# Vector engine step order and reciprocal placement in the attention score, transpose and value phases

A Trainium2 kernel in raw Bass, reviewed for correctness before it was run.

## The reference

~~~python
import jax
import jax.numpy as jnp
from jax import lax
import numpy as np
D_MODEL = 1024
BATCH = 1
SEQ = 512
DEPTH = 2
N_EVEN = (DEPTH + 1) // 2
N_ODD = DEPTH // 2
EPS = 1e-6
NEG_INF = -1e30
SG_HEADS = 4
SG_HEAD_DIM = D_MODEL // 8
SG_WIDTH = SG_HEADS * SG_HEAD_DIM
SG_CHUNK = 128
SC_HEADS = 4
SC_HEAD_DIM = D_MODEL // 8
SC_WIDTH = SC_HEADS * SC_HEAD_DIM
CONV_WIDTH = 3
EVEN_IN = 2 * SG_WIDTH + 3 * SC_WIDTH
EVEN_MIX = SG_WIDTH + SC_WIDTH
POOL_WINDOWS = (2, 4, 8, 16)
POOL_GROUPS = len(POOL_WINDOWS)
POOL_GROUP_DIM = D_MODEL // 16
POOL_WIDTH = POOL_GROUPS * POOL_GROUP_DIM
MLA_HEADS = 6
Q_LORA = 3 * D_MODEL // 8
KV_LORA = D_MODEL // 4
QK_NOPE = 128
QK_ROPE = 64
QK_DIM = QK_NOPE + QK_ROPE
V_DIM = 128
ROPE_THETA = 10000.0
Q_BLOCK = 128
ODD_IN = POOL_WIDTH + Q_LORA + KV_LORA + QK_ROPE
ODD_MIX = POOL_WIDTH + MLA_HEADS * V_DIM
D_FF = ((8 * D_MODEL + 3 * 256 - 1) // (3 * 256)) * 256
kernel_name = 'hybrid_sgu_conv_pool_mla_trunk'
def rms_norm(x, g):
    xf = x.astype(jnp.float32)
    y = xf * lax.rsqrt(jnp.mean(xf * xf, axis=-1, keepdims=True) + EPS)
    return (y * g.astype(jnp.float32)).astype(x.dtype)
def layer_norm(x, g):
    xf = x.astype(jnp.float32)
    mu = jnp.mean(xf, axis=-1, keepdims=True)
    xc = xf - mu
    y = xc * lax.rsqrt(jnp.mean(xc * xc, axis=-1, keepdims=True) + EPS)
    return (y * g.astype(jnp.float32)).astype(x.dtype)
def spatial_gating(u, v, ln_g, w_s, b_s):
    bsz, s, _ = v.shape
    n_chunks = s // SG_CHUNK
    v = layer_norm(v.reshape(bsz, s, SG_HEADS, SG_HEAD_DIM), ln_g.reshape(SG_HEADS, SG_HEAD_DIM))
    v = v.reshape(bsz, n_chunks, SG_CHUNK, SG_HEADS, SG_HEAD_DIM)
    causal = jnp.tril(jnp.ones((SG_CHUNK, SG_CHUNK), dtype=bool))
    w = jnp.where(causal[None], w_s, 0.0).astype(v.dtype)
    mixed = jnp.einsum('hts,bnshd->bnthd', w, v) + b_s.T.astype(v.dtype)[None, None, :, :, None]
    return u * mixed.reshape(bsz, s, SG_WIDTH)
def short_conv(b_gate, c_gate, h, conv_w):
    z = c_gate * h
    y = lax.conv_general_dilated(
        z, conv_w[:, None, :].astype(z.dtype), window_strides=(1,),
        padding=[(CONV_WIDTH - 1, 0)], dimension_numbers=('NWC', 'WIO', 'NWC'),
        feature_group_count=SC_WIDTH)
    return b_gate * y
def multiscale_pool(z, lin_w, scale):
    bsz, s, _ = z.shape
    zf = z.astype(jnp.float32)
    cs = jnp.pad(jnp.cumsum(zf, axis=1), ((0, 0), (1, 0), (0, 0)))
    t = jnp.arange(1, s + 1, dtype=jnp.float32)[None, :, None]
    groups = []
    for g, w in enumerate(POOL_WINDOWS):
        lo, hi = g * POOL_GROUP_DIM, (g + 1) * POOL_GROUP_DIM
        c = cs[..., lo:hi]
        lower = jnp.pad(c[:, :s + 1 - w], ((0, 0), (w - 1, 0), (0, 0)))
        mean = (c[:, 1:] - lower) / jnp.minimum(t, float(w))
        groups.append(mean - zf[..., lo:hi])
    pooled = jnp.stack(groups, axis=2).astype(z.dtype)
    out = jnp.einsum('bsgi,gio->bsgo', pooled, lin_w)
    return out.reshape(bsz, s, POOL_WIDTH) * scale
def rope_tables(positions):
    inv_freq = ROPE_THETA ** (-jnp.arange(0, QK_ROPE, 2, dtype=jnp.float32) / QK_ROPE)
    ang = positions.astype(jnp.float32)[..., None] * inv_freq
    return jnp.cos(ang), jnp.sin(ang)
def apply_rope(x, cos, sin):
    c = cos[:, :, None, :].astype(x.dtype)
    s = sin[:, :, None, :].astype(x.dtype)
    x1, x2 = jnp.split(x, 2, axis=-1)
    return jnp.concatenate([x1 * c - x2 * s, x2 * c + x1 * s], axis=-1)
def latent_attention(q_lat, kv_lat, k_rope, cos, sin, q_a_g, q_b, kv_a_g, kv_b, q_g, k_g):
    bsz, s, _ = q_lat.shape
    q = (rms_norm(q_lat, q_a_g) @ q_b).reshape(bsz, s, MLA_HEADS, QK_DIM)
    kv = (rms_norm(kv_lat, kv_a_g) @ kv_b).reshape(bsz, s, MLA_HEADS, QK_NOPE + V_DIM)
    k_nope, v = kv[..., :QK_NOPE], kv[..., QK_NOPE:]
    k = jnp.concatenate(
        [k_nope, jnp.broadcast_to(k_rope[:, :, None, :], (bsz, s, MLA_HEADS, QK_ROPE))], axis=-1)
    q = rms_norm(q, q_g)
    k = rms_norm(k, k_g)
    q = jnp.concatenate([q[..., :QK_NOPE], apply_rope(q[..., QK_NOPE:], cos, sin)], axis=-1)
    k = jnp.concatenate([k[..., :QK_NOPE], apply_rope(k[..., QK_NOPE:], cos, sin)], axis=-1)
    scale = QK_DIM ** -0.5
    outs = []
    for i in range(s // Q_BLOCK):
        q0, k_end = i * Q_BLOCK, (i + 1) * Q_BLOCK
        logits = jnp.einsum('bqhd,bkhd->bhqk', q[:, q0:k_end], k[:, :k_end]).astype(jnp.float32) * scale
        mask = (q0 + jnp.arange(Q_BLOCK))[:, None] >= jnp.arange(k_end)[None, :]
        p = jax.nn.softmax(jnp.where(mask, logits, NEG_INF), axis=-1).astype(v.dtype)
        outs.append(jnp.einsum('bhqk,bkhd->bqhd', p, v[:, :k_end]))
    return jnp.concatenate(outs, axis=1).reshape(bsz, s, MLA_HEADS * V_DIM)
def swiglu(h, w_gate, w_up, w_down):
    return (jax.nn.silu(h @ w_gate) * (h @ w_up)) @ w_down
def setup_inputs(seed: int = 0) -> dict:
    key = jax.random.key(seed)
    k = jax.random.split(key, 23)
    f32 = jnp.float32
    def nrm(kk, shape, fan_in):
        return jax.random.normal(kk, shape, f32) * (fan_in ** -0.5)
    def gain(kk, shape, noise=0.02):
        return 1.0 + noise * jax.random.normal(kk, shape, f32)
    x = jax.random.normal(k[0], (BATCH, SEQ, D_MODEL), f32)
    positions = (jnp.arange(SEQ, dtype=jnp.int32)[None, :]
                 + jax.random.randint(k[1], (BATCH, 1), 0, SEQ, dtype=jnp.int32))
    return {
        'x': x,
        'positions': positions,
        'mix_norm': gain(k[2], (DEPTH, D_MODEL)),
        'ffn_norm': gain(k[3], (DEPTH, D_MODEL)),
        'even_w_in': nrm(k[4], (N_EVEN, D_MODEL, EVEN_IN), D_MODEL),
        'sg_ln_g': gain(k[5], (N_EVEN, SG_WIDTH)),
        'sg_w_s': nrm(k[6], (N_EVEN, SG_HEADS, SG_CHUNK, SG_CHUNK), SG_CHUNK),
        'sg_b_s': gain(k[7], (N_EVEN, SG_HEADS, SG_CHUNK), 0.1),
        'sc_conv_w': nrm(k[8], (N_EVEN, CONV_WIDTH, SC_WIDTH), CONV_WIDTH),
        'even_w_out': nrm(k[9], (N_EVEN, EVEN_MIX, D_MODEL), EVEN_MIX),
        'odd_w_in': nrm(k[10], (N_ODD, D_MODEL, ODD_IN), D_MODEL),
        'pool_w': nrm(k[11], (N_ODD, POOL_GROUPS, POOL_GROUP_DIM, POOL_GROUP_DIM), POOL_GROUP_DIM),
        'pool_scale': gain(k[12], (N_ODD, POOL_WIDTH), 0.1),
        'q_a_norm': gain(k[13], (N_ODD, Q_LORA)),
        'q_b': nrm(k[14], (N_ODD, Q_LORA, MLA_HEADS * QK_DIM), Q_LORA),
        'kv_a_norm': gain(k[15], (N_ODD, KV_LORA)),
        'kv_b': nrm(k[16], (N_ODD, KV_LORA, MLA_HEADS * (QK_NOPE + V_DIM)), KV_LORA),
        'q_norm': gain(k[17], (N_ODD, QK_DIM)),
        'k_norm': gain(k[18], (N_ODD, QK_DIM)),
        'odd_w_out': nrm(k[19], (N_ODD, ODD_MIX, D_MODEL), ODD_MIX),
        'ffn_w_gate': nrm(k[20], (DEPTH, D_MODEL, D_FF), D_MODEL),
        'ffn_w_up': nrm(k[21], (DEPTH, D_MODEL, D_FF), D_MODEL),
        'ffn_w_down': nrm(k[22], (DEPTH, D_FF, D_MODEL), D_FF),
    }
def reference(x, positions, mix_norm, ffn_norm, even_w_in, sg_ln_g, sg_w_s, sg_b_s, sc_conv_w,
              even_w_out, odd_w_in, pool_w, pool_scale, q_a_norm, q_b, kv_a_norm, kv_b, q_norm,
              k_norm, odd_w_out, ffn_w_gate, ffn_w_up, ffn_w_down):
    cos, sin = rope_tables(positions)
    for layer in range(DEPTH):
        i = layer // 2
        h = rms_norm(x, mix_norm[layer])
        if layer % 2 == 0:
            proj = h @ even_w_in[i]
            u, v, b_gate, c_gate, hv = jnp.split(
                proj, [SG_WIDTH, 2 * SG_WIDTH, 2 * SG_WIDTH + SC_WIDTH, 2 * SG_WIDTH + 2 * SC_WIDTH], axis=-1)
            a_out = spatial_gating(jax.nn.gelu(u, approximate=False), jax.nn.gelu(v, approximate=False),
                                   sg_ln_g[i], sg_w_s[i], sg_b_s[i])
            b_out = short_conv(b_gate, c_gate, hv, sc_conv_w[i])
            x = x + jnp.concatenate([a_out, b_out], axis=-1) @ even_w_out[i]
        else:
            proj = h @ odd_w_in[i]
            z_pool, q_lat, kv_lat, k_rope = jnp.split(
                proj, [POOL_WIDTH, POOL_WIDTH + Q_LORA, POOL_WIDTH + Q_LORA + KV_LORA], axis=-1)
            c_out = multiscale_pool(z_pool, pool_w[i], pool_scale[i])
            d_out = latent_attention(q_lat, kv_lat, k_rope, cos, sin, q_a_norm[i], q_b[i],
                                     kv_a_norm[i], kv_b[i], q_norm[i], k_norm[i])
            x = x + jnp.concatenate([c_out, d_out], axis=-1) @ odd_w_out[i]
        h = rms_norm(x, ffn_norm[layer])
        x = x + swiglu(h, ffn_w_gate[layer], ffn_w_up[layer], ffn_w_down[layer])
    return x
_drawn_inputs = setup_inputs
def setup_inputs(seed=0):
    import zlib
    import numpy as np
    out = dict(_drawn_inputs(seed))
    spreads = {}
    factors = {'ffn_norm': 3.616,
     'sg_ln_g': 8.0,
     'q_a_norm': 8.0,
     'kv_a_norm': 8.0,
     'q_norm': 8.0,
     'k_norm': 8.0,
     'pool_scale': 8.0}
    for name, (base, spread) in spreads.items():
        noise = np.random.default_rng([zlib.crc32(name.encode()), seed]).standard_normal(out[name].shape)
        drawn = base * np.exp(spread * noise) if base else spread * noise
        out[name] = jnp.asarray(drawn.astype(out[name].dtype))
    for name, factor in factors.items():
        out[name] = (out[name] * factor).astype(out[name].dtype)
    return out
~~~

## The kernel before

This version passed the check below.

Parts that the change does not touch are left out, as marked.

~~~python
from contextlib import ExitStack
import concourse.bass as bass
from concourse import mybir
F32 = mybir.dt.float32
F32R = mybir.dt.float32r
BF16 = mybir.dt.bfloat16
I32 = mybir.dt.int32
ACT = mybir.ActivationFunctionType
ALU = mybir.AluOpType
AX = mybir.AxisListType
P = 128
T = 512
TT = T // P
D = 1024
KC = D // P
EPS = 1e-6
NEG = -2.0 ** 100
FF = 2816
HC = FF // P // 2
HEADS = 6
PAIRS = HEADS // 2
QK = 192
QC, KVC = 3, 2
SM_SCALE = QK ** -0.5
U_EIN, U_EOUT, U_F0 = 0, 10, 14
U_OIN, U_PAIR, U_OOUT, U_F1 = 52, 56, 59, 63
N_UNITS = 101
HALF_UNITS = HC + KC
H_EIN, H_EOUT, H_F0, H_OIN, H_OOUT, H_F1 = 0, 8, 12, 34, 38, 42
WARM_UP = 12
W_UNIT = 2 * KC * P
W_DOWN = HC * P
W_LAST_IN = KC * 2 * P
W_PAIR = QC * 3 * P + KVC * 2 * P + KVC * 2 * P
SLOT = max(W_UNIT, W_PAIR)
C_MIX, C_FFN, C_CONV, C_PSCALE, C_LAT, C_QG, C_QGR, C_KG, C_KGR, C_INVF, C_POOLW, C_POOLFIX, N_COLS = (
    0, 16, 32, 44, 46, 51, 52, 53, 54, 55, 56, 58, 90)
S_RV, S_SUM, S_MEAN, S_VAR, S_VR, S_LAT, S_RQ2, S_Q, S_SF, S_MX, S_NB, S_RS, S_RI, S_EPS, N_SMALL = (
    0, 4, 20, 36, 52, 68, 76, 80, 88, 96, 104, 112, 120, 128, 132)
EVEN_ORDER = [("c", 0), ("h", 0), ("b", 0), ("c", 1), ("h", 1), ("b", 1),
              ("c", 2), ("h", 2), ("b", 2), ("c", 3), ("h", 3), ("b", 3)]
PROJ = ["q0", "k0", "k1", "q1", "qr", "s0", "s1", "v0", "v1", "qs"]
FIRST = [("P", o, 0) for o in range(7)] + [("F", 0, 0), ("P", 7, 0), ("P", 8, 0), ("P", 9, 0), ("G", 0, 0), ("Q", 0, 0)]
SCORES = [("S", 0, 0), ("S", 0, 1), ("S", 0, 2), ("S", 0, 3), ("S", 1, 0), ("T", 0, 0), ("E", 0, 0), ("S", 1, 1),
          ("T", 0, 1), ("E", 1, 0), ("S", 1, 2), ("T", 0, 2), ("S", 1, 3), ("T", 0, 3)]
VALUES = [("P", 0, 1), ("O", 0, 0), ("V", 0, 0), ("T", 1, 0), ("P", 1, 1), ("O", 1, 0), ("T", 1, 1), ("P", 2, 1),
          ("T", 1, 2), ("P", 3, 1), ("T", 1, 3), ("P", 4, 1), ("P", 5, 1), ("P", 6, 1), ("F", 0, 1), ("V", 1, 0),
          ("P", 7, 1), ("P", 8, 1), ("P", 9, 1), ("G", 0, 1), ("Q", 0, 1)]
def pair_steps():
    steps = [(w, a, 0, 0) for w, a, _ in FIRST]
    for p in range(PAIRS):
        steps += [(w, a, i, p) for w, a, i in SCORES]
        for w, a, i in VALUES:
            if w in "PFGQ":
                if p + 1 < PAIRS:
                    steps.append((w, a, 0, p + 1))
            elif w != "O" or p == PAIRS - 1:
                steps.append((w, a, i, p))
    return steps
def unit_width(n):
    for base in (U_F0, U_F1):
        if base <= n < base + 2 * HALF_UNITS:
            return W_UNIT if (n - base) % HALF_UNITS < HC else W_DOWN
    if U_PAIR <= n < U_OOUT:
        return W_PAIR
    return W_UNIT
def trunk(nc, xT, pos, cols_d, sg_g, sg_b, sg_w, pool_w, w_ein, w_eout, w_oin, w_pair, w_oout, w_gu, w_dn, out):
    with ExitStack() as ctx:
        def sem(name):
            return ctx.enter_context(nc.semaphore(name))
        here = [nc.sbuf_base + 31 & ~31]
        def at(name, shape, dt, offset):
            return nc.alloc_sbuf_tensor_at(name, shape, dt, offset=offset)
        def sb(name, shape, dt=F32):
            n = 4
            for s in shape[1:]:
                n *= s
            off = here[0]
            here[0] += n + 31 & ~31
            return at(name, shape, dt, off), off
        x, _ = sb("x", [P, KC, T])
        gxh, gx_at = sb("gxh", [P, KC, T], F32R)
        gxl, _ = sb("gxl", [P, KC, T], F32R)
        hidh, hidh_at = sb("hidh", [P, HC, T], F32R)
        hidl, hidl_at = sb("hidl", [P, HC, T], F32R)
        mixh, mixl = hidh, hidl
        raw = [sb(f"raw{i}", [P, SLOT])[0] for i in range(2)]
        wh = [sb(f"wh{i}", [P, SLOT], F32R)[0] for i in range(2)]
        wl = [sb(f"wl{i}", [P, SLOT], F32R)[0] for i in range(2)]
        rstd, _ = sb("rstd", [P, T])
        acc, _ = sb("acc", [P, T])
        gate_s, gate_at = sb("gate_s", [P, T])
        up_s, up_at = sb("up_s", [P, T])
        cosT, _ = sb("cosT", [P, T])
        sinT, _ = sb("sinT", [P, T])
        ident, _ = sb("ident", [P, P])
        identb, _ = sb("identb", [P, P], BF16)
        mask, _ = sb("mask", [P, P])
        maskb, _ = sb("maskb", [P, P], BF16)
        ones, _ = sb("ones", [P, P])
        half_rows, _ = sb("half_rows", [P, 2])
        head_ones, _ = sb("head_ones", [P, 2, 2])
        cols, _ = sb("cols", [P, N_COLS])
        sm, _ = sb("sm", [P, N_SMALL])
        pwr, _ = sb("pwr", [P, 2, P])
        mixer_at = here[0]
        gv, gv_at = sb("gv", [P, TT, T])
        vnh, _ = sb("vnh", [P, TT, T], F32R)
        vnl, _ = sb("vnl", [P, TT, T], F32R)
        mixed, _ = sb("mixed", [P, 4, T])
        wsr, _ = sb("wsr", [P, 4, P])
        wsh, _ = sb("wsh", [P, 4, P], F32R)
        wsl, _ = sb("wsl", [P, 4, P], F32R)
        bbc, _ = sb("bbc", [P, 4, P])
        lng, _ = sb("lng", [P, T])
        cb, _ = sb("cb", [P, T])
        z, _ = sb("z", [P, T + 2])
        y, _ = sb("y", [P, T])
        assert here[0] <= nc.sbuf_usable_end, here[0]
        posi = at("posi", [P, T], I32, gv_at)
# ... lines 121 to 132 left out
        PADW = T + 15
# ... lines 134 to 136 left out
        def tile_of(i):
            return slice(P * i * (i + 1) // 2, P * (i + 1) * (i + 2) // 2)
        pwh = at("pwh", [P, 2, P], F32R, pt_at + 12544)
        pwl = at("pwl", [P, 2, P], F32R, pt_at + 13568)
# ... lines 141 to 147 left out
        PROBW = P * TT * (TT + 1) // 2
# ... lines 149 to 155 left out
        G = gx_at
# ... lines 157 to 166 left out
        bank = [ctx.enter_context(nc.psum_tensor(f"bank{i}", [P, T], F32)) for i in range(8)]
# ... lines 168 to 237 left out
        score_max = sem("score_max")
        prob_exp = sem("prob_exp")
        row_recip = sem("row_recip")
        prob_n = sem("prob_n")
        prob_t = sem("prob_t")
# ... lines 243 to 247 left out
        def col(c):
            return cols[:, c:c + 1]
        g4 = gv[:].rearrange("p t (h d) -> p (t h) d", d=P)
        def s16(a):
            return sm[:, a:a + 16].rearrange("p (g e) -> p g e", e=1).broadcast_to([P, 16, P])
        def s_bank(q):
            return bank[(3, 4, 7)[q % 8 % 3]]
        @block.sync
        def _(sp):
# ... lines 257 to 302 left out
        def _(pool):
# ... lines 304 to 373 left out
            pool.wait_ge(lat_sq, 2)
            for what, a, i, p in pair_steps():
                kind = PROJ[a] if what == "P" else ""
                if kind in ("k0", "k1"):
                    pool.wait_ge(proj_sq, 5 * p + a + 1)
                    pool.tensor_tensor(sqk[:, a - 1, :], sqk[:, a - 1, :], krsq[:], ALU.add).then_inc(k_sum, 1)
                elif kind == "qr":
# ... lines 381 to 384 left out
                    pool.tensor_tensor(qdir[:], qx[:], cosT[:], ALU.mult).then_inc(q_dir, 1)
                elif what == "F":
                    pool.wait_ge(rk_done, 1)
                    pool.wait_ge(q_dir, p + 1)
                    pool.wait_ge(k_r, 2 * p + 1)
                    pool.tensor_tensor(krp[0:64, :], rk[0:64, :], fk[0:64, 0, :], ALU.mult).then_inc(kr_f, 1)
                elif what == "S":
                    q = 4 * (2 * p + a) + i
                    pool.wait_ge(row_recip, q + 1)
                    t = prob[a][:, tile_of(i)]
                    pool.tensor_scalar(t, t, sm[:, S_RI + q % 8:S_RI + q % 8 + 1], None, ALU.mult).then_inc(prob_n, 1)
            residual_sumsq(lambda c: pool.wait_ge(out_read, 2 * H_OOUT + c + 1), gate_s[:])
        @block.scalar
        def _(act):
# ... lines 399 to 403 left out
            def split(n, i=None):
                s = n % 2
                w = unit_width(n)
                if i is None:
                    act.wait_ge(raw_landed[s], 16 * (n // 2 + 1))
                    if n >= 2:
# ... lines 410 to 415 left out
            def rsqrt(dst, src, scale):
                link(act.activation(dst, src, ACT.Ln, bias=sm[:, S_EPS:S_EPS + 1], scale=scale))
                return act.activation(dst, dst, ACT.Exp, scale=-0.5)
            def norm(k):
                act.wait_ge(norm_mm, k)
# ... lines 421 to 423 left out
            def gate_step(n, h, i=None):
                k = 0 if i is None else 2 * i
                g = h - H_F0 if h < H_OIN else h - H_F1 + 2 * HC
                c = (g % HC) + k
                act.wait_ge(out_read, 2 * k + 2 * h + 1)
                act.activation(gate_s[:], gate_s[:], ACT.Silu).then_inc(silu_done, 1)
                act.wait_ge(prod_done, k + g + 1)
                dst = hidh[:, c, :] if i is None else hidh[:, bass.ds(c, 1), :].rearrange("p a t -> p (a t)")
                act.activation(dst, gate_s[:], ACT.Copy).then_inc(hid_hi, 1)
            def down_gx(g, k, m, i=None):
                if i is None:
                    act.wait_ge(x_done, k + m + 1)
                    gx(m, g)
# ... lines 437 to 442 left out
            def ffn(base, hbase, layer, gain_next):
                for half in range(2):
# ... lines 445 to 458 left out
                    with act.Fori(0, 3) as i:
                        for j in range(2):
                            if half == 1 and gain_next is not None:
                                down_gx(gain_next, k, j, i)
                            split(n + 2 + j, i)
                    for m in range(6, 8):
                        if half == 1 and gain_next is not None:
                            down_gx(gain_next, k, m)
                        if n + m + 2 < N_UNITS:
# ... lines 468 to 548 left out
            def latent_scales():
# ... lines 550 to 557 left out
                act.activation(sm[:, S_LAT:S_LAT + 8], sm[:, S_LAT:S_LAT + 8], ACT.Exp, scale=-0.5).then_inc(lat_r, 1)
            for what, a, i, p in pair_steps():
                b = 10 * p
                head = 2 * p + a
                q = 4 * head + i
                src = bank[(b + a) % 3][:, :]
                kind = PROJ[a] if what == "P" else ""
                if kind in ("k0", "k1"):
                    if p == 0 and kind == "k0":
                        latent_scales()
                    act.wait_ge(proj_read, 8 * p + a + 1)
                    act.activation(sqk[:, a - 1, :], kk[:, a - 1, :], ACT.Square).then_inc(proj_sq, 1)
                elif kind in ("q0", "q1"):
                    o = a // 3
                    if p == 0 and o == 0:
                        act.wait_ge(lat_lo, QC + KVC)
                        act.wait_ge(lat_sq, 1)
# ... lines 575 to 577 left out
                elif kind == "qr":
                    act.wait_ge(proj, 9 * p + a + 1)
                    act.activation(sqr[:], src, ACT.Square).then_inc(proj_sq, 1)
                    if p == 0:
                        for c in range(2):
                            act.wait_ge(pool_mm, c + 1)
                            act.activation(mixh[:, c, :], bank[3 + c][:, :], ACT.Copy,
                                           scale=col(C_PSCALE + c)).then_inc(mx_hi, 1)
                elif what == "F":
                    for o in range(2):
                        act.wait_ge(proj, 9 * p + 6 + o)
# ... lines 589 to 591 left out
                    for o in range(2):
                        act.activation(fk[:, o, :], fk[:, o, :], ACT.Exp, scale=-0.5).then_inc(k_r, 1)
                elif what == "G":
                    act.wait_ge(k_f, 2 * p + 1)
                    act.activation(knh[:, 0, :], kk[:, 0, :], ACT.Copy).then_inc(k_hi, 1)
# ... lines 597 to 602 left out
                    act.activation(knh[:, 1, :], kk[:, 1, :], ACT.Copy).then_inc(k_hi, 1)
                elif what == "Q":
                    sq = sm[:, S_Q:S_Q + 8]
                    act.wait_ge(proj_read, 8 * p + 6)
                    link(act.activation(sq, sq, ACT.Ln, bias=sm[:, S_EPS:S_EPS + 1], scale=1.0 / QK))
                    act.activation(sq, sq, ACT.Exp, scale=-0.5).then_inc(q_r, 1)
                elif what == "E":
                    act.wait_ge(proj, 9 * p + 8) if a == 0 else act.wait_ge(unit_used, U_PAIR + p + 1)
                    for t in range(2):
                        tt = 2 * a + t
                        act.activation(vh[:, tt, :], bank[(b + 7 + a) % 3][:, t * 256:t * 256 + 256], ACT.Copy,
                                       scale=sm[:, S_LAT + 4 + tt:S_LAT + 5 + tt]).then_inc(proj_hi, 1)
                elif what == "S":
                    act.wait_ge(score_max, q + 1)
                    if p:
                        act.wait_ge(prob_t, q - 7)
                    act.activation(prob[a][:, tile_of(i)], s_bank(q)[:, 0:P * (i + 1)], ACT.Exp,
                                   bias=sm[:, S_NB + q % 8:S_NB + q % 8 + 1],
                                   scale=sm[:, S_SF + 4 * a + i:S_SF + 4 * a + i + 1],
                                   accum_out=sm[:, S_RS + q % 8:S_RS + q % 8 + 1]).then_inc(prob_exp, 1)
                elif what == "T":
                    act.wait_ge(prob_t, q + 1)
                    act.activation(pth[:, 0:i + 1, P * i:P * i + P],
                                   bank[5 + q % 2][:, 0:P * (i + 1)].rearrange("p (j q) -> p j q", q=P),
                                   ACT.Copy).then_inc(pt_hi, 1)
                elif what == "V":
                    act.wait_ge(pv, head + 1)
                    act.activation(mixh[:, 2 + head, :], bank[7][:, :], ACT.Copy).then_inc(mx_hi, 1)
# ... lines 631 to 639 left out
        def _(dve):
# ... lines 641 to 645 left out
            def split(n, i=None):
                s = n % 2
                w = unit_width(n)
                for k, (a, b) in enumerate(((0, w // 2), (w // 2, w))):
                    if i is None:
                        dve.wait_ge(split_hi, 2 * n + k + 1)
                    else:
# ... lines 653 to 658 left out
            def out_bank(h, o):
                return bank[2 * (h % 2) + o]
            def wait_out(n, h, o):
                dve.wait_ge(half_ready, h + 1) if o == 0 else dve.wait_ge(unit_used, n + 1)
            def gate_step(n, h, i=None):
                k = 0 if i is None else 2 * i
                g = h - H_F0 if h < H_OIN else h - H_F1 + 2 * HC
                c = (g % HC) + k
# ... lines 667 to 675 left out
                dve.wait_ge(hid_hi, k + g + 1)
                if i is None:
                    hi, lo = hidh[:, c, :], hidl[:, c, :]
                else:
# ... lines 680 to 682 left out
            def rotate(src, swapped):
                for g in range(4):
                    a, b = 32 * g, 32 * (g ^ 1)
                    ins = dve.tensor_tensor(swapped[b:b + 32, :], src[a:a + 32, :], sinT[a:a + 32, :], ALU.mult)
                return ins
            def down_step(n, m, g, k, i=None):
                e = 0 if i is None else 2 * i
                dve.wait_ge(unit_used, e + n + 1)
                b = bank[4 + n % 2][:, :]
                if i is None:
                    xm, cm, hi, lo = x[:, m, :], None if g is None else col(g + m), gxh[:, m, :], gxl[:, m, :]
                else:
                    mm = e + m
                    xm = x[:, bass.ds(mm, 1), :].rearrange("p a t -> p (a t)")
                    hi = gxh[:, bass.ds(mm, 1), :].rearrange("p a t -> p (a t)")
                    lo = gxl[:, bass.ds(mm, 1), :].rearrange("p a t -> p (a t)")
                    cm = None if g is None else cols[:, bass.ds(g + mm, 1)]
                dve.tensor_tensor(xm, xm, b, ALU.add).then_inc(x_done, 1)
                if g is not None:
                    dve.wait_ge(gx_hi, e + k + m + 1)
                    dve.scalar_tensor_tensor(out=lo, in0=xm, scalar=cm, in1=hi,
# ... lines 704 to 813 left out
                dve.tensor_tensor(mixed[:, h, :].rearrange("p (n t) -> p n t", t=P),
                                  bank[4 + h][:, :].rearrange("p (n t) -> p n t", t=P),
                                  bbc[:, h:h + 1, :].broadcast_to([P, 4, P]), ALU.add).then_inc(mix_read, 1)
            for k in range(8, 10):
                for o in range(2):
                    j = 2 * (k - 8) + o
                    h = H_EIN + k - 2
                    wait_out(k, h, o)
                    dve.tensor_tensor(gate_s[:], out_bank(h, o)[:, :], rstd[:], ALU.mult).then_inc(out_read, 1)
                    dve.wait_ge(u_gelu, j + 1)
                    dve.wait_ge(mix_read, 4)
                    dve.tensor_tensor(up_s[:], gate_s[:], mixed[:, j, :], ALU.mult).then_inc(mx_f, 1)
                    dve.wait_ge(mx_hi, 5 + j)
                    dve.tensor_tensor(mixl[:, j, :], up_s[:], mixh[:, j, :], ALU.subtract).then_inc(mx_lo, 1)
                split(k + 2)
            def out_proj(base, hbase, g, k0):
                for k in range(4):
                    for o in range(2):
                        m = 2 * k + o
                        wait_out(base + k, hbase + k, o)
                        dve.tensor_tensor(x[:, m, :], x[:, m, :], out_bank(hbase + k, o)[:, :],
                                          ALU.add).then_inc(out_read, 1)
                        gx(m, g, k0)
                    split(base + k + 2)
            out_proj(U_EOUT, H_EOUT, C_FFN, KC)
            ffn(U_F0, H_F0, 0, C_MIX + KC)
            dve.wait_ge(norm_done, 4)
            for c in range(2):
                dve.memset(zp[c][:, 0:15], 0.0)
            dve.wait_ge(aconst, 3)
            dve.tensor_tensor(pwl[:], pwr[:], pwh[:], ALU.subtract).then_inc(pw_lo, 1)
            for k in range(4):
                for o in range(2):
                    i = 2 * k + o - 2
                    h = H_OIN + k
                    wait_out(U_OIN + k, h, o)
                    dst = zp[o][:, 15:] if i < 0 else lat[:, i, :]
                    dve.tensor_tensor(dst, out_bank(h, o)[:, :], rstd[:], ALU.mult).then_inc(out_read, 1)
                    if 0 <= i < QC + KVC:
                        dve.wait_ge(lat_hi, i + 1)
                        dve.scalar_tensor_tensor(out=latl[:, i, :], in0=lat[:, i, :], scalar=col(C_LAT + i),
                                                 in1=lath[:, i, :], op0=ALU.mult,
                                                 op1=ALU.subtract).then_inc(lat_lo, 1)
                split(U_OIN + k + 2)
                if k == 2:
                    for c in range(2):
                        dve.wait_ge(pooled_hi, c + 1)
                        dve.tensor_tensor(mixl[:, 2 + c, :], pm[c][:], mixh[:, 2 + c, :],
                                          ALU.subtract).then_inc(pooled_lo, 1)
            def rotary_key():
                dve.wait_ge(lat_mm, 1)
                link(dve.tensor_scalar(rk[:], lat[:, 5, :], col(C_KGR), None, ALU.mult))
                dve.tensor_tensor(rot[0][:], rk[:], cosT[:], ALU.mult)
                link(rotate(rk, rot[1]))
                dve.tensor_tensor(rk[:], rot[0][:], rot[1][:], ALU.add).then_inc(rk_done, 1)
                dve.wait_ge(lat_r, 2)
                link(dve.tensor_tensor(sm[:, S_RQ2:S_RQ2 + 4], sm[:, S_LAT:S_LAT + 4], sm[:, S_LAT:S_LAT + 4],
                                       ALU.mult))
            twice = lambda c: sm[:, c:c + 4].rearrange("p (a t) -> p a t", a=1).broadcast_to([P, 2, 4])
            both = lambda ap: ap.rearrange("p (a t) -> p a t", a=2)
            exped = None
            for what, a, i, p in pair_steps():
                b = 10 * p
                head = 2 * p + a
                q = 4 * head + i
                src = bank[(b + a) % 3][:, :]
                kind = PROJ[a] if what == "P" else ""
                if exped is not None:
                    dve.wait_ge(prob_exp, exped + 1)
                    e = exped % 8
                    dve.reciprocal(sm[:, S_RI + e:S_RI + e + 1], sm[:, S_RS + e:S_RS + e + 1]).then_inc(row_recip, 1)
                exped = q if what == "S" else None
                if kind in ("k0", "k1"):
                    if p == 0 and kind == "k0":
                        rotary_key()
                    dve.wait_ge(proj, 9 * p + a + 1)
                    if p:
                        dve.wait_ge(pair_lo, 4 * p)
                    dve.tensor_tensor(kk[:, a - 1, :], src, rkv[:], ALU.mult).then_inc(proj_read, 1)
                elif kind in ("q0", "q1"):
                    o = a // 3
                    dve.wait_ge(proj_hi, 6 * p + o + 1)
                    dve.scalar_tensor_tensor(out=qnl[:, o, :], in0=src, scalar=col(C_QG), in1=qnh[:, o, :],
                                             op0=ALU.mult, op1=ALU.subtract).then_inc(proj_read, 1)
                elif kind == "qr":
                    dve.wait_ge(proj_sq, 5 * p + 5)
                    if p == 0:
                        dve.wait_ge(lat_sq, 2)
                    dve.tensor_scalar(qx[:], src, col(C_QGR), None, ALU.mult).then_inc(proj_read, 1)
                    dve.wait_ge(proj_read, 8 * p + 5)
                    if p:
                        dve.wait_ge(prob_t, 8 * p)
                    link(rotate(qx, qswap))
                    dve.wait_ge(q_dir, p + 1)
                    dve.tensor_tensor(qx[:], qdir[:], qswap[:], ALU.add).then_inc(q_rot, 1)
                    if p == 0:
                        for c in range(2):
                            dve.wait_ge(mx_hi, KC + c + 1)
                            dve.scalar_tensor_tensor(out=mixl[:, c, :], in0=bank[3 + c][:, :],
                                                     scalar=col(C_PSCALE + c), in1=mixh[:, c, :], op0=ALU.mult,
                                                     op1=ALU.subtract).then_inc(mx_lo, 1)
                elif what == "F":
                    for o in range(2):
                        dve.wait_ge(k_r, 2 * p + o + 1)
                        dve.scalar_tensor_tensor(out=kk[:, o, :], in0=kk[:, o, :], scalar=col(C_KG),
                                                 in1=fk[:, o, :], op0=ALU.mult, op1=ALU.mult).then_inc(k_f, 1)
                        if o == 0:
                            dve.wait_ge(k_r, 2 * p + 2)
                            dve.tensor_tensor(krp[64:P, :], rk[64:P, :], fk[64:P, 1, :], ALU.mult).then_inc(kr_v, 1)
                    if p == 0:
                        dve.tensor_scalar(pth[:, 3, 2 * P:3 * P], ident[:], 0.0, None, ALU.mult)
                        dve.tensor_scalar(ptl[:, 3, 2 * P:3 * P], ident[:], 0.0, None, ALU.mult)
                elif what == "G":
                    dve.wait_ge(k_hi, 4 * p + 1)
                    dve.tensor_tensor(knl[:, 0, :], kk[:, 0, :], knh[:, 0, :], ALU.subtract).then_inc(pair_lo, 1)
                    dve.wait_ge(k_hi, 4 * p + 2)
                    dve.tensor_tensor(qrl[:], qx[:], qrh[:], ALU.subtract).then_inc(pair_lo, 1)
                    dve.wait_ge(k_hi, 4 * p + 3)
                    dve.tensor_tensor(krl[:], krp[:], krh[:], ALU.subtract).then_inc(pair_lo, 1)
                    dve.wait_ge(k_hi, 4 * p + 4)
                    dve.tensor_tensor(knl[:, 1, :], kk[:, 1, :], knh[:, 1, :], ALU.subtract).then_inc(pair_lo, 1)
                elif what == "Q":
                    dve.wait_ge(proj, 9 * p + 9)
                    if p:
                        dve.wait_ge(sf_done, p)
                    sums = bank[(b + 9) % 3][:, 0:8].rearrange("p (t a) -> p a t", a=2)
                    dve.tensor_tensor(both(sm[:, S_Q:S_Q + 8]), sums, twice(S_RQ2), ALU.mult).then_inc(proj_read, 1)
                    dve.wait_ge(q_r, p + 1)
                    dve.scalar_tensor_tensor(out=both(sm[:, S_SF:S_SF + 8]), in0=both(sm[:, S_Q:S_Q + 8]),
                                             scalar=SM_SCALE, in1=twice(S_LAT), op0=ALU.mult,
                                             op1=ALU.mult).then_inc(sf_done, 1)
                elif what == "E":
                    dve.wait_ge(proj_hi, 6 * p + 4 + 2 * a)
                    for t in range(2):
                        tt = 2 * a + t
                        ins = dve.scalar_tensor_tensor(out=vl[:, tt, :],
                                                       in0=bank[(b + 7 + a) % 3][:, t * 256:t * 256 + 256],
                                                       scalar=sm[:, S_LAT + 4 + tt:S_LAT + 5 + tt],
                                                       in1=vh[:, tt, :], op0=ALU.mult, op1=ALU.subtract)
                    ins.then_inc(proj_read, 1)
                elif what == "S":
                    dve.wait_ge(score, q + 1)
                    dve.wait_ge(sf_done, p + 1)
                    link(dve.tensor_reduce(sm[:, S_MX + q % 8:S_MX + q % 8 + 1], s_bank(q)[:, 0:P * (i + 1)], AX.X, ALU.max))
                    dve.scalar_tensor_tensor(out=sm[:, S_NB + q % 8:S_NB + q % 8 + 1], in0=sm[:, S_MX + q % 8:S_MX + q % 8 + 1],
                                             scalar=-1.0, in1=sm[:, S_SF + 4 * a + i:S_SF + 4 * a + i + 1],
                                             op0=ALU.mult, op1=ALU.mult).then_inc(score_max, 1)
                elif what == "T":
                    dve.wait_ge(pt_hi, q + 1)
                    dve.tensor_tensor(ptl[:, 0:i + 1, P * i:P * i + P],
                                      bank[5 + q % 2][:, 0:P * (i + 1)].rearrange("p (j q) -> p j q", q=P),
                                      pth[:, 0:i + 1, P * i:P * i + P], ALU.subtract).then_inc(pt_lo, 1)
                elif what == "V":
                    dve.wait_ge(mx_hi, KC + 2 + head + 1)
                    dve.tensor_tensor(mixl[:, 2 + head, :], bank[7][:, :], mixh[:, 2 + head, :],
                                      ALU.subtract).then_inc(mx_lo, 1)
                    if a == 0:
                        split(U_PAIR + p + 2)
            out_proj(U_OOUT, H_OOUT, C_FFN + KC, 3 * KC)
            ffn(U_F1, H_F1, 1, None)
        @block.tensor
        def _(pe):
            def mm3(dst, wa, wb, xa, xb, start, stop):
                pe.matmul(dst, wb, xa, start=start, stop=False)
                pe.matmul(dst, wa, xb, start=False, stop=False)
                return pe.matmul(dst, wa, xa, start=False, stop=stop)
            def arrived(n, i=None):
                if i is None:
                    pe.wait_ge(split_lo, 2 * (n + 1))
                else:
                    pe.wait_ge(split_lo, 4 * i + 2 * (n + 1))
            def two_out(n, h, xh_, xl_, order=range(KC), before=None, width=(P, P), free=True):
                arrived(n)
                if free and h >= 2:
                    pe.wait_ge(out_read, 2 * (h - 1))
                s = n % 2
                for o in range(2):
                    for k, kc in enumerate(order):
                        if before:
                            before(o, kc)
                        a = (o * KC + kc) * P
                        ins = mm3(bank[2 * (h % 2) + o][:, :], wh[s][:, a:a + P], wl[s][:, a:a + P],
                                  xh_[:, kc, :], xl_[:, kc, :], k == 0, k == KC - 1)
                    ins.then_inc(half_ready if o == 0 else unit_used, 1)
            def norm(k):
                pe.wait_ge(sumsq, k)
                pe.matmul((bank[2] if k == 1 else bank[6])[:, :], ones[:], acc[:], start=True, stop=True).then_inc(norm_mm, 1)
            def gate_body(n, h, i=None):
                s = n % 2
                for o in range(2):
                    for kc in range(KC):
                        a = (o * KC + kc) * P
                        ins = mm3(bank[2 * (h % 2) + o][:, :], wh[s][:, a:a + P], wl[s][:, a:a + P],
                                  gxh[:, kc, :], gxl[:, kc, :], kc == 0, kc == KC - 1)
                    ins.then_inc(half_ready if o == 0 else unit_used, 1)
            def down_body(n, m, g, done, i=None):
                arrived(n, i)
                if i is not None:
                    pe.wait_ge(x_done, 2 * i + done + m - 1)
                elif done:
                    pe.wait_ge(x_done, done)
                s = n % 2
                for kc in range(HC):
                    if kc in (0, HC - 1):
                        pe.wait_ge(hid_lo, g + HC - (kc == 0))
                    ks = slice(kc * P, kc * P + P)
                    ins = mm3(bank[4 + s][:, :], wh[s][:, ks], wl[s][:, ks], hidh[:, kc, :], hidl[:, kc, :],
                              kc == 0, kc == HC - 1)
# ... lines 1022 to 1046 left out
            for n in range(2):
                for k in range(4):
                    kc = 4 * n + k
                    pe.wait_ge(first_lo, k // 2 + 1) if n == 0 and k % 2 == 0 else pe.wait_ge(split_lo, 2 * n + 1 + k // 2)
                    pe.wait_ge(gx_lo, kc + 1)
                    for t in range(TT):
# ... lines 1053 to 1146 left out
            def out_part(o, chunks):
                s = U_OOUT % 2
                for kc in chunks:
                    w = slice((o * KC + kc) * P, (o * KC + kc + 1) * P)
                    ins = mm3(bank[2 * (H_OOUT % 2) + o][:, :], wh[s][:, w], wl[s][:, w], mixh[:, kc, :],
                              mixl[:, kc, :], kc == 0, kc == KC - 1)
                return ins
            for what, a, i, p in pair_steps():
                head = 2 * p + a
                q = 4 * head + i
                N = P * (i + 1)
                ts = slice(i * P, i * P + P)
                if what == "P":
                    if p == 0 and PROJ[a] == "q1":
                        latent_norms()
                    if p == 0 and PROJ[a] == "qr":
                        pooling()
                    project(p, a)
                elif what == "S":
                    if i == 0:
                        pe.wait_ge(pair_lo, 4 * p + 3 + a)
                        if p == 0 and a == 0:
                            pe.wait_ge(mx_lo, KC + 2)
                    if q % 8 >= 3:
                        pe.wait_ge(prob_exp, q - 2)
                    elif q % 8 == 2 and p:
                        pe.wait_ge(mx_lo, KC + 2 + head)
                    elif p:
                        pe.wait_ge(prob_exp, 8 * p)
                    r = slice(64 * a, 64 * a + 64)
                    dst = s_bank(q)
                    W = max(N, 2 * P)
                    mm3(dst[:, 0:W], qnh[:, a, ts], qnl[:, a, ts], knh[:, a, 0:W], knl[:, a, 0:W], True, False)
                    mm3(dst[:, 0:W], qrh[r, ts], qrl[r, ts], krh[r, 0:W], krl[r, 0:W], False, False)
                    pe.matmul(dst[:, N - P:N], identb[:], maskb[:], start=False, stop=True).then_inc(score, 1)
                elif what == "T":
                    pe.wait_ge(prob_n, q + 1)
                    if q >= 2:
# ... lines 1185 to 1190 left out
                    ins.then_inc(prob_t, 1)
                elif what == "V":
                    pe.wait_ge(pt_lo, 4 * (head + 1))
                    pe.wait_ge(proj_read, 8 * (p + 1))
                    if a:
                        pe.wait_ge(mx_lo, KC + 2 + head)
                    else:
                        pe.wait_ge(prob_exp, 8 * p + 6)
                    for j in range(TT):
                        hs = slice(a * P, a * P + P)
# ... lines 1201 to 1203 left out
                    ins.then_inc(pv, 1)
                elif what == "O":
                    if a == 0:
                        arrived(U_OOUT)
# ... lines 1208 to 1219 left out
def kernel(**inputs):
# ... lines 1221 to 1224 left out
    def chunks(w):
        k, m = w.shape
        return w.reshape(k // P, P, m // P, P).transpose(2, 1, 0, 3).reshape(m // P, P, k)
    def pairs(c, order):
        return np.stack([np.concatenate([c[order[i]], c[order[i + 1]]], axis=1) for i in range(0, len(order), 2)])
    ein = a["even_w_in"][0]
    v_units = ein[:, 512:1024].reshape(2, 4, P, 512).transpose(0, 2, 1, 3).reshape(2, P, W_UNIT)
# ... lines 1232 to 1251 left out
    def columns(v):
        return v.reshape(-1, P).T
    conv = a["sc_conv_w"][0].reshape(3, 4, P).transpose(2, 1, 0).reshape(P, 12)
    twice = lambda v: np.concatenate([v, v])[:, None]
# ... lines 1256 to 1260 left out
    cols = np.concatenate([
        columns(a["mix_norm"].reshape(-1)), columns(a["ffn_norm"].reshape(-1)), conv, columns(a["pool_scale"][0]),
        columns(a["q_a_norm"][0]), columns(a["kv_a_norm"][0]), qg[:P, None], twice(qg[P:]), kg[:P, None],
        twice(kg[P:]), np.tile(freq, 4)[:, None], (1.0 / row_window).astype(np.float32),
# ... lines 1265 to 1278 left out
    for name, v in arrays.items():
        v = np.ascontiguousarray(v)
        feeds[f"in_{name}"] = v
        args.append(nc.dram_tensor(f"in_{name}", v.shape, mybir.dt.from_np(v.dtype), kind="ExternalInput").ap())
    args.append(nc.dram_tensor("out_T", (P, KC, T), F32, kind="ExternalOutput").ap())
    trunk(nc, *args)
    r = run_bass_kernel_spmd(nc, [feeds], core_ids=[0])
    return np.ascontiguousarray(r.results[0]["out_T"].transpose(1, 0, 2).reshape(D, T).T)[None]
~~~

## The change

The change lets the vector engine compute each score tile's row maximum ahead of the transpose and value evacuations queued before it, so that the scalar engine's exponentials receive their bias sooner. A helper, `maxima_first`, derives the vector engine's step list from `pair_steps()` by moving every "S" step in front of the "T" and "E" steps that directly precede it. The reciprocal of the previous row sum moves behind the next maximum when two "S" steps follow each other, so the vector engine does not wait for an exponential before it starts the next reduction. The other engines keep their order, and the semaphore counts are unchanged.

~~~diff
--- before.py
+++ after.py
@@ -56,8 +56,16 @@
                     steps.append((w, a, 0, p + 1))
             elif w != "O" or p == PAIRS - 1:
                 steps.append((w, a, i, p))
     return steps
+def maxima_first(steps):
+    order = []
+    for step in steps:
+        at = len(order)
+        while step[0] == "S" and at and order[at - 1][0] in "TE":
+            at -= 1
+        order.insert(at, step)
+    return order
 def unit_width(n):
     for base in (U_F0, U_F1):
         if base <= n < base + 2 * HALF_UNITS:
             return W_UNIT if (n - base) % HALF_UNITS < HC else W_DOWN
@@ -870,20 +878,22 @@
                 link(dve.tensor_tensor(sm[:, S_RQ2:S_RQ2 + 4], sm[:, S_LAT:S_LAT + 4], sm[:, S_LAT:S_LAT + 4],
                                        ALU.mult))
             twice = lambda c: sm[:, c:c + 4].rearrange("p (a t) -> p a t", a=1).broadcast_to([P, 2, 4])
             both = lambda ap: ap.rearrange("p (a t) -> p a t", a=2)
+            def invert_sum(q):
+                dve.wait_ge(prob_exp, q + 1)
+                c = q % 8
+                dve.reciprocal(sm[:, S_RI + c:S_RI + c + 1], sm[:, S_RS + c:S_RS + c + 1]).then_inc(row_recip, 1)
             exped = None
-            for what, a, i, p in pair_steps():
+            for what, a, i, p in maxima_first(pair_steps()):
                 b = 10 * p
                 head = 2 * p + a
                 q = 4 * head + i
                 src = bank[(b + a) % 3][:, :]
                 kind = PROJ[a] if what == "P" else ""
-                if exped is not None:
-                    dve.wait_ge(prob_exp, exped + 1)
-                    e = exped % 8
-                    dve.reciprocal(sm[:, S_RI + e:S_RI + e + 1], sm[:, S_RS + e:S_RS + e + 1]).then_inc(row_recip, 1)
-                exped = q if what == "S" else None
+                if exped is not None and what != "S":
+                    invert_sum(exped)
+                    exped = None
                 if kind in ("k0", "k1"):
                     if p == 0 and kind == "k0":
                         rotary_key()
                     dve.wait_ge(proj, 9 * p + a + 1)
@@ -957,8 +967,11 @@
                     link(dve.tensor_reduce(sm[:, S_MX + q % 8:S_MX + q % 8 + 1], s_bank(q)[:, 0:P * (i + 1)], AX.X, ALU.max))
                     dve.scalar_tensor_tensor(out=sm[:, S_NB + q % 8:S_NB + q % 8 + 1], in0=sm[:, S_MX + q % 8:S_MX + q % 8 + 1],
                                              scalar=-1.0, in1=sm[:, S_SF + 4 * a + i:S_SF + 4 * a + i + 1],
                                              op0=ALU.mult, op1=ALU.mult).then_inc(score_max, 1)
+                    if exped is not None:
+                        invert_sum(exped)
+                    exped = q
                 elif what == "T":
                     dve.wait_ge(pt_hi, q + 1)
                     dve.tensor_tensor(ptl[:, 0:i + 1, P * i:P * i + P],
                                       bank[5 + q % 2][:, 0:P * (i + 1)].rearrange("p (j q) -> p j q", q=P),
~~~

## The check

The check is the build for the chip, then a run in the instruction-level simulator with its race detector on. The run must end, and the outputs must be finite and agree with the reference within bounds. The ways it can end:

A. it passes
B. a data race: two accesses to the same memory (SBUF, PSUM or DRAM) that nothing orders, a PSUM bank conflict among them
C. a semaphore race: a wait that different increments can meet, or an increment or clear that is not ordered with a wait and can change what the wait sees
D. deadlock or hang: instructions wait on each other for ever, whether the build finds the cycle, the simulator stops, or the run times out
E. NaN or inf turns up in an output or on the way
F. wrong values: finite, but they differ from the reference by more than the check allows
G. a read of memory that was never written or still holds another tile's data, or an access out of bounds
H. the build refuses the kernel: no space, an operand or instruction that the hardware rules do not allow, or a check of the builder such as low-precision accumulation
I. the chip stops the program with an error

## The review, before the run

**Vector order after the change (highest risk).** `SCORES` per pair is S00 S01 S02 S03 S10 T00 E0 S11 T01 E1 S12 T02 S13 T03. `maxima_first` scans back through the list it is building, with `while step[0] == "S" and at and order[at - 1][0] in "TE"`.
- S11 passes E0 and T00, giving S10 S11 T00 E0.
- T01 and E1 are then appended, so S12 faces an unbroken run T00 E0 T01 E1 and passes all four. It lands right after S11.
- S13 passes T02 as well and lands after S12.

The result is S00 S01 S02 S03 S10 S11 S12 S13 T00 E0 T01 E1 T02 T03. Each S moves ahead of every T and E of the block, not only of its immediate neighbours.

**Against the tensor engine's order, pair 0.** PE still runs S10 T00 S11 T01 S12 T02 S13 T03.
- Vector S13 (q = 7) needs `dve.wait_ge(score, q + 1)`, that is score ≥ 8. PE's S13 supplies it, after PE's T02.
- PE T02 (q = 2) writes `bank[5 + q % 2]`, bank 5, which T00 (q = 0) also used. The vector engine reads that bank in its own T00 and only then increments `pt_lo`.
- The body of PE's `if q >= 2:` is not shown, but it must hold a wait equivalent to `pt_lo >= q - 1`. No other shown wait orders the vector engine's T00 read before PE's T02 write. `prob_n` ≥ 3 follows from `row_recip` 3, which the old vector order reached before T00. PE S12 waits only for `prob_exp` ≥ 4. Without a `pt_lo` wait the earlier version would have raced on bank 5, and it passed.
- So PE T02 waits for vector T00. Vector T00 is queued behind vector S13, S13 waits for PE S13, and PE S13 is queued behind PE T02. The cycle is closed.

**Progress up to that point.**
- Vector q = 0..4 run as PE produces scores. PE's `prob_exp` waits of q − 2 are met, because ACT follows `score_max`.
- `invert_sum(0)` now follows the maximum of q = 1. Pool's `row_recip` ≥ 1 and PE T00's `prob_n` ≥ 1 are met.
- PE S11, T01 and S12 proceed, since q < 2 has no `pt_lo` wait on T.
- ACT T00, E0, S11, T01, E1 and S12 need `prob_t` 1 and 2, `proj` 8, `unit_used` and `score_max` 6 and 7. All arrive.
- The vector engine finishes q = 6 and `invert_sum(5)`, then stops at score ≥ 8 with the score count at 7. PE stops at T02 with `pt_lo` at 0.
- ACT then stops at T02 on `prob_t` ≥ 3, and Pool on `row_recip` ≥ 7.

**Checked and safe.**
- Reciprocals: each q is inverted once and in order, and the last one runs before T00 because `what != "S"`. `row_recip` counts are kept.
- Small slots: S_MX, S_NB, S_RS and S_RI use q % 8, so hoisting within one pair reuses no slot.
- Score banks 3, 4 and 7: PE still waits for the exponential that follows the maximum.
- The late E evacuation (banks 1 and 2 in pair 0) is guarded by `proj_read` before the next pair's projections.
- T steps keep their order on the vector engine, so `pt_lo` values keep their meaning.
- Shapes, dtypes, indices and arithmetic are unchanged, and no new tile is read.

**Least trusted place.** The `while` loop in `maxima_first`, whose hoist has no bound, against the two transpose banks. A hoist over one T–E group at a time would leave S12 behind T00, and PE's T02 could proceed.

Chances: A 3%, B 2%, C 1%, D 92%, E 0.5%, F 0.5%, G 0.5%, H 0.3%, I 0.2%.

Forecast: D.

## The result

The version deadlocked.

~~~text
DeadlockException: Deadlock detected!
simulate(): machine quiescent with 36 timeline(s) still parked — deadlock:
  core 0 I-1333: parked on SemWait { wait: SyncWait { sync_type: semaphore, id: 184, ant_name: Some("prob_t"), wait_mode: sem_ge_imm, wait_value: Some(3), wait_reg: None }, receive_overhead_ns: 8 }
  core 0 I-1335: parked on DeviceAcquire { device: Engine { engine: Activation, component: WAIT_STAGE }, role: OTHER, parts: DeviceParts { mask: 65535, mode: 0 } }
  core 0 I-1337: parked on DeviceAcquire { device: Engine { engine: Activation, component: WAIT_STAGE }, role: OTHER, parts: DeviceParts { mask: 65535, mode: 0 } }
  core 0 I-1339: parked on DeviceAcquire { device: Engine { engine: Activation, component: WAIT_STAGE }, role: OTHER, parts: DeviceParts { mask: 65535, mode: 0 } }
  core 0 I-1340: parked on DeviceAcquire { device: Engine { engine: Activation, component: WAIT_STAGE }, role: OTHER, parts: DeviceParts { mask: 65535, mode: 0 } }
  core 0 I-1342: parked on DeviceAcquire { device: Engine { engine: Activation, component: WAIT_STAGE }, role: OTHER, parts: DeviceParts { mask: 65535, mode: 0 } }
  core 0 I-1344: parked on DeviceAcquire { device: Engine { engine: Activation, component: WAIT_STAGE }, role: OTHER, parts: DeviceParts { mask: 65535, mode: 0 } }
  core 0 I-2632: parked on SemWait { wait: SyncWait { sync_type: semaphore, id: 179, ant_name: Some("score"), wait_mode: sem_ge_imm, wait_value: Some(8), wait_reg: None }, receive_overhead_ns: 11 }
  core 0 I-313: parked on SemWait { wait: SyncWait { sync_type: semaphore, id: 118, ant_name: Some("split_lo"), wait_mode: sem_ge_imm, wait_value: Some(118), wait_reg: None }, receive_overhead_ns: 0 }
  core 0 I-5194: parked on DeviceAcquire { device: Engine { engine: PE, component: WAIT_STAGE }, role: OTHER, parts: DeviceParts { mask: 65535, mode: 0 } }
  core 0 I-5194: parked on SemWait { wait: SyncWait { sync_type: semaphore, id: 186, ant_name: Some("pt_lo"), wait_mode: sem_ge_imm, wait_value: Some(1), wait_reg: None }, receive_overhead_ns: 29 }
  core 0 I-5195: parked on DeviceAcquire { device: Engine { engine: PE, component: WAIT_STAGE }, role: OTHER, parts: DeviceParts { mask: 65535, mode: 0 } }
  core 0 I-5196: parked on DeviceAcquire { device: Engine { engine: PE, component: WAIT_STAGE }, role: OTHER, parts: DeviceParts { mask: 65535, mode: 0 } }
  core 0 I-5198: parked on DeviceAcquire { device: Engine { engine: PE, component: WAIT_STAGE }, role: OTHER, parts: DeviceParts { mask: 65535, mode: 0 } }
[cut]
~~~

## The repair

A later version passed the same check. Against the failing version:

~~~diff
--- before.py
+++ after.py
@@ -52,25 +52,27 @@
         steps += [(w, a, i, p) for w, a, i in SCORES]
         for w, a, i in VALUES:
             if w in "PFGQ":
                 if p + 1 < PAIRS:
                     steps.append((w, a, 0, p + 1))
             elif w != "O" or p == PAIRS - 1:
                 steps.append((w, a, i, p))
     return steps
 def maxima_first(steps):
-    order = []
+    order, held = [], []
     for step in steps:
-        at = len(order)
-        while step[0] == "S" and at and order[at - 1][0] in "TE":
-            at -= 1
-        order.insert(at, step)
-    return order
+        if step[0] in "TE":
+            held.append(step)
+        elif step[0] == "S":
+            order, held = order + [step] + held, []
+        else:
+            order, held = order + held + [step], []
+    return order + held
 def unit_width(n):
     for base in (U_F0, U_F1):
         if base <= n < base + 2 * HALF_UNITS:
             return W_UNIT if (n - base) % HALF_UNITS < HC else W_DOWN
     if U_PAIR <= n < U_OOUT:
         return W_PAIR
     return W_UNIT
 def trunk(nc, xT, pos, cols_d, sg_g, sg_b, sg_w, pool_w, w_ein, w_eout, w_oin, w_pair, w_oout, w_gu, w_dn, out):
     with ExitStack() as ctx:
~~~

## Why

**The fault.** It lies in the first `maxima_first`:

`while step[0] == "S" and at and order[at - 1][0] in "TE":`
`at -= 1`

The scan runs over the list being built. Once an S has been moved forward, it no longer separates the T and E steps around it, and the next S passes all of them. For head pair 0, writing steps as letter, head, tile (E with its half only):

- `pair_steps()`, followed by the tensor engine: S00 S01 S02 S03 S10 T00 E0 S11 T01 E1 S12 T02 S13 T03.
- The vector engine after the change: S00 S01 S02 S03 S10 S11 S12 S13 T00 E0 T01 E1 T02 T03.

**Code order on each engine.** On the tensor engine, T02 (q = 2) stands before S13 (q = 7). On the vector engine, S13 now stands before T00 (q = 0).

**The cycle.**
- The vector engine, at S13, waits at `dve.wait_ge(score, q + 1)` with q = 7, that is score ≥ 8. The trace prints `score` with `wait_value: Some(8)`. The eighth increment is the tensor engine's S13, which stands behind its T02.
- The tensor engine is parked on `pt_lo` with `wait_value: Some(1)`. T is the step whose wait is left out, under `if q >= 2:`. The shown `pt_lo` wait, in V, asks for at least 4, so a value of 1 fits T02, the first T with q ≥ 2. The shown increment of `pt_lo` is the vector engine's T, and its first is T00, behind S13.

So the tensor engine's T02 waits for the vector engine's T00, and the vector engine's S13 waits for the tensor engine's S13. Neither can move.

**The other semaphore waits that are printed fit it.**
- `prob_t` ≥ 3 is the scalar engine's T02, from `act.wait_ge(prob_t, q + 1)`. It agrees that the tensor engine has finished only two transposes.
- `split_lo` ≥ 118 is 2 × (58 + 1), so unit 58 = `U_PAIR + 2`. The vector engine splits that unit in V of pair 0, behind the stop.

**The repair.** Only the body of `maxima_first` changes. T and E steps go into `held`, and `order + [step] + held` releases them directly after the next S. An S therefore passes only the T and E steps that follow the previous S. The vector order becomes S00 S01 S02 S03 S10 S11 T00 E0 S12 T01 E1 S13 T02 T03.

- T00 now precedes S12. It needs the tensor engine's T00, whose shown wait is `prob_n` ≥ 1. `pt_lo` reaches 1, and T02 and then S13 can run on the tensor engine.
- T01 precedes S13, so `pt_lo` reaches 2 before the vector engine waits for score ≥ 8. By the same spacing the tensor engine's T03 would need 2.
- The branch `order + held + [step]`, and the final `order + held`, release pending steps before any other step and at the end.

This cures the fault. No wait is removed or weakened, and the transpose banks are still protected. `invert_sum` and its new place after the maximum are the same in the failing and the passing version, and neither wait of the cycle is theirs, so they have no part in it.

**Not settled.** The tensor engine's T wait and the `split_lo` waiter stand in lines that are left out. The printed list of parked timelines is cut. Pairs 1 and 2 get the same bad order but were never reached.

## On a chip

Yes: it would hang on a chip as well, because each wait can be met only by an instruction queued behind the other blocked wait. The Trainium skill's page on debugging hangs names unsatisfiable semaphore waits as a cause of kernel hangs, and its PSUM page makes the vector queue strict FIFO and has matmuls run in program order. This was not run on a chip.

## The review in hindsight

The review was right in both the letter and the cause. The deciding step was to write out the list that `maxima_first` really builds, instead of taking the loop to move one S past the T and E before it: "S12 faces an unbroken run T00 E0 T01 E1 and passes all four."

The second step was to lay that order beside the unchanged tensor engine order and look for a wait that runs backwards. The `pt_lo` wait is in lines that are left out. The review inferred it from bank reuse in `bank[5 + q % 2]` and from the fact that the earlier version passed the race detector. It gave the value as `q - 1`, which is 1 for q = 2, and the trace prints exactly that. The stops it predicted at score ≥ 8 and `prob_t` ≥ 3 are printed too. Its stop for Pool, `row_recip` ≥ 7, is not in the printed part of the list.

It also named the direction of the cure: a hoist over one T–E group at a time leaves S12 behind T00, which is what the repair does. No real flaw shows in the reasoning.

## What to carry to other kernels

When one engine's step order is changed and the others keep theirs, write out the generated order in full and set it beside each unchanged order. For every step that moved forward, find the producer of its wait on the other engine, then check whether anything before that producer waits for a step that was passed over. The number of buffers between the engines, here two transpose banks, limits the reach of such a move, and other waits may limit it further. A reordering loop that scans its own output can move a step much further than one group.
